# A change to a kernel

A Trainium2 kernel in Tile. Each change is traced through the code before it is run; then its result is given, and at the end why.

## The inputs

From the reference program:

~~~python
D_MODEL = 1024
BATCH = 1
SEQ = 512
DEPTH = 1
GRID_W = 64
N_HEADS = 8
HEAD_DIM = 64
ATTN_WIDTH = N_HEADS * HEAD_DIM
CONV_WIDTH = D_MODEL // 2
CONV_K = 3
WIN_ROWS_MAX = 8
WIN_COLS = 16
Q_COL_BLOCK = 16
KEY_COL_SPAN = 32
D_FF = 4 * D_MODEL
EPS = 1e-6
NEG_INF = -1e30
PROJ_SPLITS = [ATTN_WIDTH, ATTN_WIDTH, ATTN_WIDTH, CONV_WIDTH, CONV_WIDTH, CONV_WIDTH, D_MODEL]
PROJ_WIDTH = 3 * ATTN_WIDTH + 3 * CONV_WIDTH + 2 * D_MODEL
DEPTH_2 = 2
N_A_LAYERS = DEPTH_2 // 2
N_B_LAYERS = DEPTH_2 - N_A_LAYERS
D_FF_2 = 2816
RMS_EPS = 1e-6
RWKV_HEAD = 64
RWKV_HEADS = D_MODEL // RWKV_HEAD
DECAY_LORA = 64
AAA_LORA = 64
GATE_LORA = 128
GN_EPS = 64e-5
ATT_HEAD = 64
Q_HEADS = D_MODEL // ATT_HEAD
KV_HEADS = 4
GROUP = Q_HEADS // KV_HEADS
WINDOW = 128
BLOCK = 128
KV_WIDTH = KV_HEADS * ATT_HEAD
MASK_VALUE = -1e30
_drawn_inputs = setup_inputs
def setup_inputs(seed=0):
    out = dict(first_inputs(seed))
    for name, value in second_inputs(seed + 1).items():
        if name != "x":
            out[name + "_2"] = value
    return out
def setup_inputs(seed=0):
    import zlib
    import numpy as np
    out = dict(_drawn_inputs(seed))
    spreads = {}
    factors = {'q_norm_g': 8.0,
     'k_norm_g': 8.0,
     'rwkv_w1_2': 8.0,
     'rwkv_w2_2': 8.0,
     'rwkv_gn_b_2': 3.492,
     'attn_b_q_2': 8.0}
    for name, (base, spread) in spreads.items():
        noise = np.random.default_rng([zlib.crc32(name.encode()), seed]).standard_normal(out[name].shape)
        drawn = base * np.exp(spread * noise) if base else spread * noise
        out[name] = __import__('jax').numpy.asarray(drawn.astype(out[name].dtype))
    for name, factor in factors.items():
        out[name] = (out[name] * factor).astype(out[name].dtype)
    return out
~~~

## The kernel

This version passes the check below. Parts that the changes do not touch are left out, as marked.

~~~python
import bisect
import heapq
import math
from contextlib import ExitStack
import numpy as np
import concourse.bass as bass
import concourse.tile as tile
from concourse import mybir
from concourse._compat import with_exitstack
F32 = mybir.dt.float32
F32R = mybir.dt.float32r
I32 = mybir.dt.int32
AF = mybir.ActivationFunctionType
ALU = mybir.AluOpType
AX = mybir.AxisListType
PSUM = bass.MemoryType.PSUM
P = 128
T = 512
D = 1024
DC = D // P
NEG = -1e30
NA = 56
WARM = 6
BEFORE = 44
SLACKS = {"gn_task": 6.0, "prep": 2.5, "scan_task": 2.0}
GROUPS = ((0, 7), (7, 15), (15, 22))
BANKS = {"m": 4, "t": 4}
URGENT = {"task": 1000, "gn_task": 1000, "run": 1000}
_VEC = {}
def _vec_layout():
    col = 0
    for name, n in [
        ("norm1_g", 8), ("norm2_g", 8), ("norm_g", 96), ("conv_w", 12), ("qk_g", 2), ("mu", 48),
        ("a0", 8), ("k_a", 8), ("r_k", 8), ("gn_g", 8), ("gn_b", 8), ("kv_norm_g", 8),
        ("b_k", 2), ("b_q", 8), ("b_o", 8),
    ]:
        _VEC[name] = col
        col += n
    return col
NVEC = _vec_layout()
C_ID, C_ONES, C_BONES, C_UBLK, C_MA, C_SWA, C_SEL = 0, 128, 256, 384, 512, 640, 896
NCST = C_SEL + 1
R_KK, R_BV, R_SINK = 0, 1024, 1280
NROW = R_SINK + 16
class _Lane:
    def __init__(self):
        self.s, self.e = [], []
    def place(self, ready, dur):
        s, e = self.s, self.e
        i, t = bisect.bisect_right(e, ready), ready
        if i < len(s) and s[i] <= t:
            t, i = e[i], i + 1
        first, begin = i, t
        while i < len(s) and s[i] - t < dur:
            dur -= s[i] - t
            t, i = e[i], i + 1
        t += dur
        end = t
        if i > first or (first > 0 and e[first - 1] >= begin):
            if first > 0 and e[first - 1] >= begin:
                first -= 1
                begin = s[first]
            end = max(t, e[i - 1])
        s[first:i] = [begin]
        e[first:i] = [end]
        return t
class _Emit:
    SLACK = 1.1
    RINGS = {"wr": 3, "wh": 5, "wl": 5}
    def __init__(self):
        self.now, self.q, self.n, self.inside = 0.0, [], 0, False
        self.seq, self.begun = {}, set()
        self.last = self.hot = 0.0
        self.lanes = {k: _Lane() for k in ("act", "vt", "gp", "hw", "dma")}
        self.w, self.r, self.slot, self.ring, self.banks = {}, {}, {}, {}, {k: [] for k in BANKS}
        self.slots = None
        self.urgent = 0
        self.shape, self.pos = (128, 128), (0, 0)
    @staticmethod
    def keys(ap):
        name = ap.tensor.name
        width = ap.ap[0][0]
        if ap.space == bass.MemoryType.DRAM or width < 512:
            return [name]
        c0 = ap.offset % width
        c1 = c0 + sum((n - 1) * s for s, n in ap.ap[1:])
        return [(name, i) for i in range(c0 * 2 // width, c1 * 2 // width + 1)]
    def ready(self, aps):
        return max((self.w.get(k, 0.0) for ap in aps for k in self.keys(ap)), default=0.0)
    def avail(self, aps):
        return max((self.slot.get(ap.tensor.name, 0.0) if ap.space == PSUM else self.ready([ap]) for ap in aps), default=0.0)
    def new(self, ap, tag):
        name, t = ap.tensor.name, 0.0
        if tag in self.RINGS:
            ring = self.ring.setdefault(tag, [])
            if len(ring) >= self.RINGS[tag]:
                t = self.r.get(ring[-self.RINGS[tag]], 0.0)
            ring.append(name)
        elif tag in BANKS:
            banks = self.banks[tag]
            if len(banks) == BANKS[tag]:
                old = min(banks, key=lambda n: self.r.get(n, 1e9))
                t = self.r.get(old, 0.0)
                banks.remove(old)
            banks.append(name)
        elif tag == "a" and self.slots is not None and self.slots:
            t = heapq.heappop(self.slots)
        self.slot[name] = t
        for k in self.keys(ap):
            self.w[k] = t
    def free(self, tiles, n):
        if self.slots is not None:
            for t in [self.r.get(ap.tensor.name, 0.0) for ap in tiles] + [self.now] * n:
                heapq.heappush(self.slots, t)
    def gate(self, outs, t):
        return max([t] + [self.seq.get(ap.tensor.tag, 0.0) for ap in outs if self.is_new(ap)])
    @staticmethod
    def is_dram(ap):
        return ap.space == bass.MemoryType.DRAM
    def is_new(self, ap):
        return not self.is_dram(ap) and ap.tensor.name not in self.begun
    def begin(self, outs, t):
        for ap in outs:
            if self.is_new(ap):
                self.begun.add(ap.tensor.name)
                self.seq[ap.tensor.tag] = max(self.seq.get(ap.tensor.tag, 0.0), t)
    def done(self, outs, aps, t, lat):
        for ap in aps:
            n = ap.tensor.name
            self.r[n] = max(self.r.get(n, 0.0), t)
        for ap in outs:
            for k in self.keys(ap):
                self.w[k] = max(self.w.get(k, 0.0), t + lat) if self.is_dram(ap) else t + lat
    def op(self, eng, name, outs, ins):
        n = 1
        for d in (ins[0] if name == "tensor_reduce" else outs[0]).shape[1:]:
            n *= d
        small = sum(ap.shape[-1] == 1 for ap in ins[1:] if len(ap.shape) == 2)
        if eng == "act":
            dur = (0.05 if ins[0].space == PSUM else 0.094) + n / 1200.0 + 0.093 * small
        elif eng == "gp":
            dur = 0.14 + n * (0.0021 if name == "tensor_tensor" else 0.0002 if name == "memset" else 0.0035)
        else:
            fast = name == "memset" or (name in ("tensor_scalar", "tensor_copy") and ins[0].space != PSUM)
            dur = 0.07 + n / (1920.0 if fast else 960.0) + 0.06 * (small > 0)
        ready = self.gate(outs, self.ready(outs + ins))
        t = self.lanes[eng].place(ready, dur)
        if self.urgent:
            t = min(t, ready + dur + 0.2)
        self.begin(outs, t - dur)
        self.done(outs, outs + ins, t, 0.1)
    def dma(self, out, in_):
        n = 4
        for d in out.shape:
            n *= d
        t = self.lanes["hw"].place(self.gate([out], self.ready([in_] if self.is_dram(out) else [out, in_])), 0.46)
        self.begin([out], t - 0.46)
        t = self.lanes["dma"].place(t + 0.6, n / 340e3 + 0.05)
        self.done([out], [out, in_], t, 1.4)
    def tile_time(self, out, lhsT, dur):
        rows, cols = (ap.ap[0][1] for ap in (lhsT, out))
        shape = (64 if rows == 64 else 32 if rows <= 32 else 128, 64 if cols == 64 else 32 if cols <= 32 else 128)
        pos = (lhsT.offset // lhsT.ap[0][0], out.offset // out.ap[0][0])
        if shape != self.shape:
            dur += 0.09
        elif pos != self.pos:
            dur *= 0.5
        self.shape, self.pos = shape, pos
        return dur
    def pe(self, out, ins, dur):
        start = max(self.now, self.avail([out] + ins))
        if start > self.last + 2.0:
            self.hot = start
        if start < self.hot + 3.0:
            dur *= 2
        self.now = self.last = start + dur
        self.done([out], ins, self.now, 0.25)
    def spawn(self, gen):
        handle = {"done": False}
        self.n += 1
        heapq.heappush(self.q, (self.now, self.n, gen, handle))
        return handle
    def _one(self):
        due, _, gen, handle = heapq.heappop(self.q)
        self.now = max(self.now, due)
        self.urgent = URGENT.get(gen.__name__, 0)
        try:
            wait = next(gen)
        except StopIteration:
            handle["done"] = True
            return
        finally:
            self.urgent = 0
        if isinstance(wait, float):
            due = self.now + wait
        else:
            due = max(self.now, self.avail(wait) + (SLACKS.get(gen.__name__, self.SLACK) if isinstance(wait, tuple) else 0.0))
        self.n += 1
        heapq.heappush(self.q, (due, self.n, gen, handle))
    def need(self, *aps):
        if self.inside:
            return
        t = self.avail(aps)
        self.inside = True
        while self.q and self.q[0][0] <= max(t, self.now):
            self._one()
        self.inside = False
    def until(self, cond):
        assert not self.inside
        self.inside = True
        while not cond():
            self._one()
        self.inside = False
class _Engine:
    def __init__(self, em, tc, eng, name):
        self.em, self.tc, self.eng, self.name = em, tc, eng, name
    def __getattr__(self, op):
        fn = getattr(self.eng, op)
        def call(*args, **kw):
            named = [("out" if i == 0 else "in", v) for i, v in enumerate(args)] + list(kw.items())
            aps = [(k, v) for k, v in named if isinstance(v, bass.AP)]
            outs = [v for k, v in aps if k in ("out", "accum_out")]
            ins = [v for k, v in aps if k not in ("out", "accum_out")]
            if op == "dma_start":
                self.em.dma(outs[0], ins[0])
            else:
                self.em.op(self.name, op, outs, ins)
            if not self.em.urgent or op == "dma_start":
                return fn(*args, **kw)
            with self.tc.high_priority(offset=self.em.urgent):
                return fn(*args, **kw)
        return call
@with_exitstack
def tile_net(ctx: ExitStack, tc: tile.TileContext, a: dict, out: bass.AP, dbg=None, stop=None):
    nc = tc.nc
    dbg = dbg or {}
    cpool = ctx.enter_context(tc.tile_pool(name="cpool", bufs=1))
    apool = ctx.enter_context(tc.tile_pool(name="apool", bufs=NA))
    wpool = ctx.enter_context(tc.tile_pool(name="wpool", bufs=5))
    spool = ctx.enter_context(tc.tile_pool(name="spool", bufs=24))
    hpool = ctx.enter_context(tc.tile_pool(name="hpool", bufs=8))
    psum = ctx.enter_context(tc.tile_pool(name="psum", bufs=1, space=PSUM))
    dram = ctx.enter_context(tc.tile_pool(name="dram", bufs=1, space=bass.MemoryType.DRAM))
    uid = [0]
    def nm(s):
        uid[0] += 1
        return f"{s}{uid[0]}"
    live, peak = [0], [0]
    def A(dt=F32):
        live[0] += 1
        peak[0] = max(peak[0], live[0])
        t_ = apool.tile([P, T], dt, tag="a", name=nm("a"))
        em.new(t_, "a")
        return t_
    def free(*tiles, n=0):
        live[0] -= len(tiles) + n
        em.free(tiles, n)
    def room(n):
        return live[0] + n <= NA
    def S():
        return spool.tile([P, 64], F32, tag="s", name=nm("s"))
    def H():
        return HX()[:, 0:256]
    def HX():
        return hpool.tile([P, 260], F32, tag="h", name=nm("h"))
    def PS(side=None):
        tag = "t" if (em.inside if side is None else side) else "m"
        t_ = psum.tile([P, T], F32, tag=tag, name=nm(tag), bufs=BANKS[tag])
        em.new(t_, tag)
        return t_
    def dump(name, ap):
        if name in dbg:
            dma(out=dbg[name], in_=ap)
    em = _Emit()
    vt, gp, act = _Engine(em, tc, nc.vector, "vt"), _Engine(em, tc, nc.gpsimd, "gp"), _Engine(em, tc, nc.scalar, "act")
    dma = _Engine(em, tc, nc.sync, "sync").dma_start
    MUL, ADD, SUB, MAX = ALU.mult, ALU.add, ALU.subtract, ALU.max
    HALF = (slice(0, 256), slice(256, 512))
    FULL = slice(0, 512)
    cst = cpool.tile([P, NCST], F32, name="cst")
    vec = cpool.tile([P, NVEC], F32, name="vec")
    row = cpool.tile([P, NROW], F32, name="row")
    ident = cst[:, C_ID : C_ID + 128]
    ones = cst[:, C_ONES : C_ONES + 128]
    onecol = cst[:, C_ONES : C_ONES + 1]
    bones = cst[:, C_BONES : C_BONES + 128]
    ublk = cst[:, C_UBLK : C_UBLK + 128]
    mA = cst[:, C_MA : C_MA + 128]
    swam = cst[:, C_SWA : C_SWA + 256]
    def V(name, i=0):
        c = _VEC[name] + i
        return vec[:, c : c + 1]
    def mm(out_, lhsT, rhs, start=True, stop=True):
        nc.tensor.matmul(out_, lhsT=lhsT, rhs=rhs, start=start, stop=stop)
        n = 1
        for d in rhs.shape[1:]:
            n *= d
        m = lhsT.shape[-1]
        dur = 0.0025 + (max(n, 2 * m if m > 64 else m) if rhs.dtype == F32R else n * 4) / 2400.0
        em.pe(out_, [lhsT, rhs], em.tile_time(out_, lhsT, dur))
    def mm3(ps, sh, sl, mh, ml, start, stop):
        mm(ps, sh, mh, start, False)
        mm(ps, sh, ml, False, False)
        mm(ps, sl, mh, False, stop)
    def transpose(out_, in_):
        nc.tensor.transpose(out_, in_, ident[: in_.shape[0], : in_.shape[0]])
        em.pe(out_, [in_], em.tile_time(out_, in_, 0.11))
    def tt(eng, out_, in0, in1, op):
        eng.tensor_tensor(out=out_, in0=in0, in1=in1, op=op)
    def copy(out_, in_, scale=None):
        if scale is None:
            act.activation(out=out_, in_=in_, func=AF.Copy)
        else:
            act.activation(out=out_, in_=in_, func=AF.Copy, scale=scale)
    def wload(src, n, rows=P, eng=None):
        raw = wpool.tile([P, 1024], F32, tag="wr", name=nm("wr"), bufs=3)
        hi = wpool.tile([P, 1024], F32R, tag="wh", name=nm("wh"))
        lo = wpool.tile([P, 1024], F32R, tag="wl", name=nm("wl"))
        for t_, tag in ((raw, "wr"), (hi, "wh"), (lo, "wl")):
            em.new(t_, tag)
        dma(out=raw[:rows, :n], in_=src)
        copy(hi[:rows, :n], raw[:rows, :n])
        tt(eng or vt, lo[:rows, :n], raw[:rows, :n], hi[:rows, :n].bitcast(F32), SUB)
        return hi, lo
    def split_into(pair, src, cols=FULL, scale=None, eng=None):
        hi, lo = pair[0][:, cols], pair[1][:, cols]
        copy(hi, src, scale)
        if scale is None:
            tt(eng or vt, lo, src, hi.bitcast(F32), SUB)
        else:
            vt.scalar_tensor_tensor(out=lo, in0=src, scalar=scale, in1=hi.bitcast(F32), op0=MUL, op1=SUB)
    def pair():
        return A(F32R), A(F32R)
    def split(src, scale=None, eng=None):
        pr = pair()
        split_into(pr, src, FULL, scale, eng)
        return pr
    def gemm(ps, w, n, ks, xs, cols=FULL, first=None, last=None, eng=None):
        first, last = ks[0] if first is None else first, ks[1] - 1 if last is None else last
        hi, lo = wload(w[n, :, ks[0] * 128 : ks[1] * 128], (ks[1] - ks[0]) * 128, eng=eng)
        for k in range(*ks):
            sl = slice((k - ks[0]) * 128, (k - ks[0] + 1) * 128)
            em.need(ps[:, cols], hi[:, sl], lo[:, sl], xs[k][0][:, cols], xs[k][1][:, cols])
            mm3(ps[:, cols], hi[:, sl], lo[:, sl], xs[k][0][:, cols], xs[k][1][:, cols], k == first, k == last)
    def gemm_head(w, ns, xs, ready):
        pss = [PS() for _ in ns]
        ws = [wload(w[n], 1024) for n in ns]
        for hf in range(2):
            em.until(lambda: ready(hf))
            cols = HALF[hf]
            for k in range(DC):
                sl = slice(k * 128, (k + 1) * 128)
                for ps, (hi, lo) in zip(pss, ws):
                    em.need(ps[:, cols], hi[:, sl], lo[:, sl], xs[k][0][:, cols], xs[k][1][:, cols])
                    mm3(ps[:, cols], hi[:, sl], lo[:, sl], xs[k][0][:, cols], xs[k][1][:, cols], k == 0, k == DC - 1)
        return pss
# ... lines 357 to 370 left out
    def rsqrt_(y, v, tmp):
        vt.tensor_scalar(out=y.bitcast(I32), in0=v.bitcast(I32), scalar1=1, scalar2=None, op0=ALU.logical_shift_right)
        vt.tensor_scalar(out=y.bitcast(I32), in0=y.bitcast(I32), scalar1=-1.0, scalar2=float(0x5F3759DF), op0=MUL, op1=ADD)
        for _ in range(3):
            vt.scalar_tensor_tensor(out=tmp, in0=y, scalar=-0.5, in1=y, op0=MUL, op1=MUL)
            tt(vt, tmp, tmp, v, MUL)
            vt.scalar_tensor_tensor(out=y, in0=tmp, scalar=1.5, in1=y, op0=ADD, op1=MUL)
    class Stat:
        def __init__(self, eps=1e-6, pre=None, post=None):
            self.acc, self.rb, self.s = A(), None, S()
            self.y = self.s[:, 0:4]
            self.first, self.ready = [True, True], [False, False]
            self.eps, self.pre, self.post = eps, pre, post
        def add(self, src, cols=FULL, eng=None):
            hs = [hf for hf in range(2) if cols in (FULL, HALF[hf])]
            if self.first[hs[0]]:
                act.activation(out=self.acc[:, cols], in_=src, func=AF.Square)
                for hf in hs:
                    self.first[hf] = False
            else:
                q = A()
                act.activation(out=q[:, cols], in_=src, func=AF.Square)
                tt(eng or gp, self.acc[:, cols], self.acc[:, cols], q[:, cols], ADD)
                free(q)
        def task(self, hf, bcast=True):
# ... lines 396 to 412 left out
            if bcast:
                d = H()
                tt(vt, d.rearrange("p (j t) -> p j t", j=2), ident.unsqueeze(1).broadcast_to([P, 2, 128]),
                   y.unsqueeze(2).broadcast_to([P, 2, 128]), MUL)
                yield (d,)
                ps = PS()
                mm(ps[:, 0:256], ones, d)
                if self.rb is None:
                    self.rb = A()
                copy(self.rb[:, HALF[hf]], ps[:, 0:256])
            self.ready[hf] = True
        def all(self):
            return self.ready[0] and self.ready[1]
    def when(cond, fn):
        def g():
            while not cond():
                yield 0.25
            fn()
        return em.spawn(g())
    def attention(units, depth):
        state = {"next": 0, "busy": 0}
        def run(u):
            yield from u()
            state["busy"] -= 1
        while state["next"] < len(units) or state["busy"]:
            while state["busy"] < depth and state["next"] < len(units):
                em.spawn(run(units[state["next"]]))
                state["next"] += 1
                state["busy"] += 1
            yield 0.1
# ... lines 443 to 446 left out
    for _ in range(WARM):
        mm(ps[:, 0:256], t_[:, 0:128], t_)
    x, xs, wq = [], [], {}
    for c in range(DC):
        x.append(A())
        dma(out=x[c], in_=a["x"][:, c * T : (c + 1) * T])
        if c == 0:
            dma(out=vec, in_=a["vec"])
        for k, n in {0: ((0, 1), (1, 1)), 2: ((2, 2),), 4: ((4, 2),)}.get(c, ()):
            hi, lo = wload(a["w_qkv"][0][:, k * 512 : (k + n) * 512], n * 512)
            for i in range(n):
                wq[k + i] = (hi[:, i * 512 : (i + 1) * 512], lo[:, i * 512 : (i + 1) * 512])
        if c == 0:
            xs.append(split(x[0], V("norm1_g", 0)))
    dma(out=cst, in_=a["cst"])
    xs += [split(x[c], V("norm1_g", c)) for c in range(1, DC)]
    st = Stat()
    for c in range(DC):
        st.add(x[c], eng=vt if c % 2 else gp)
    for hf in range(2):
        em.spawn(st.task(hf))
    y1, y1s = st.y, []
    def squared():
        t_ = S()
        tt(vt, t_[:, 0:4], y1, y1, MUL)
        y1s.append(t_)
    when(st.all, squared)
    def qk_part(part, pss):
        raw, ss = [], S()
        for j in range(4):
# ... lines 477 to 481 left out
            vt.tensor_reduce(out=ss[:, 8 * j : 8 * j + 8], in_=sq.rearrange("p (h d) -> p h d", h=8), axis=AX.X, op=ADD)
        while not y1s:
            yield 0.25
        s2 = S()
        f, tmp, v = s2[:, 0:32], s2[:, 32:64], ss[:, 0:32]
        v3, f3 = (t_.rearrange("p (j h) -> p j h", j=4) for t_ in (v, f))
        tt(vt, v3, v3, y1s[0][:, 0:4].unsqueeze(2).broadcast_to([P, 4, 8]), MUL)
        vt.tensor_scalar(out=v, in0=v, scalar1=1.0 / 64, scalar2=1e-6, op0=MUL, op1=ADD)
        rsqrt_(f, v, tmp)
        vt.scalar_tensor_tensor(out=f3, in0=f3, scalar=0.125 if part == 0 else 1.0,
                                in1=y1.unsqueeze(2).broadcast_to([P, 4, 8]), op0=MUL, op1=MUL)
        for j in range(4):
            t3 = raw[j].rearrange("p (h d) -> p h d", h=8)
            tt(vt, t3, t3, f[:, 8 * j : 8 * j + 8].unsqueeze(2).broadcast_to([P, 8, 64]), MUL)
        for c in range(4):
            ps = PS()
# ... lines 498 to 528 left out
    VAR = (0, 1, 1, 2)
    ya = [None] * 4
    bias_t, po_t = {}, {}
    def na_unit(hp, j):
        HE = [(e, slice(64 * e, 64 * e + 64)) for e in range(2)]
        def unit():
            for hd in (2 * hp, 2 * hp + 1):
                if hd not in bias_t:
                    bias_t[hd] = bias_p.tile([P, 768], F32, tag="bias", name=nm("bias"))
# ... lines 538 to 574 left out
    with tc.tile_pool(name="bpool", bufs=4) as bias_p:
# ... lines 576 to 589 left out
            def tap(o, s, w):
                vt.scalar_tensor_tensor(out=cv[:, o[0] : o[1]], in0=z[:, s[0] : s[1]], scalar=w,
                                        in1=cv[:, o[0] : o[1]], op0=MUL, op1=ADD)
# ... lines 593 to 602 left out
    def rows_first(ap):
        return ap.rearrange("p (c r) -> p r c", r=8)
    def natural(ap):
        return ap.rearrange("p (r c) -> p r c", c=64)
# ... lines 607 to 630 left out
    class Entry:
        def __init__(self, gname=None, gidx=0):
            self.gname, self.gidx = gname, gidx
            self.xs = [pair() for _ in range(DC)] if gname else None
            self.st = Stat()
            self.n = [0, 0]
        def add(self, c, cols=FULL):
            if self.xs:
                split_into(self.xs[c], h[c][:, cols], cols, V(self.gname, self.gidx + c))
            self.st.add(h[c][:, cols], cols)
            for hf in range(2):
                if cols in (FULL, HALF[hf]):
                    self.n[hf] += 1
                    if self.n[hf] == DC:
                        em.spawn(self.st.task(hf))
        def full(self, hf):
            return self.n[hf] == DC
# ... lines 648 to 668 left out
        def mlp_hidden(j, ps):
            r = A()
            act.activation(out=r, in_=ps, func=AF.Relu)
            vt.scalar_tensor_tensor(out=r, in0=ps, scalar=0.0, in1=r, op0=MAX, op1=MUL)
            hid[j] = split(r, eng=gp)
# ... lines 674 to 689 left out
        def mlp_out(n, ps, cols):
            t_ = A()
            tt(vt, t_[:, cols], ps[:, cols], r2[:, cols], MUL)
            tt(vt, h[n][:, cols], t_[:, cols], h[n][:, cols], ADD)
            if gi == 3:
                en2.add(n, cols)
# ... lines 696 to 715 left out
    def post_norm(hf, o, so, gidx, on_h):
        yield from so.task(hf)
        cols = HALF[hf]
        for c in range(DC):
            oc = o[c] if o[c].shape[1] == 256 else o[c][:, cols]
            tt(gp if c % 4 == 3 else vt, oc, oc, so.rb[:, cols], MUL)
            vt.scalar_tensor_tensor(out=h[c][:, cols], in0=oc, scalar=V("norm_g", gidx + c),
                                    in1=h[c][:, cols], op0=MUL, op1=ADD)
            on_h(c, cols)
            if c % 2:
                yield 0.0
    class Finish:
        def __init__(self, h, en):
            self.h, self.en = h, en
            self.o, self.h_t = {}, {}
            em.spawn(self.turn())
        def turn(self):
            for j in range(4):
                while not self.en.full(j // 2):
                    yield 0.25
                for c in range(2):
                    ps, hs = PS(), self.h[4 * c : 4 * c + 4]
                    yield (ps, *hs)
                    for i in range(4):
                        transpose(ps[:, i * 128 : (i + 1) * 128], hs[i][:, j * 128 : (j + 1) * 128])
                    self.h_t[j, c] = A()
                    copy(self.h_t[j, c], ps)
        def group(self, lo_, hi_, hid, halves):
            def x_of(k, j):
                if lo_ == 0:
                    xh, xl, b = *hid[k], j
                else:
                    xh, xl, b = *halves[j // 2][k], j % 2
                return xh[:, b * 128 : (b + 1) * 128], xl[:, b * 128 : (b + 1) * 128]
# ... lines 750 to 764 left out
            def step(k, j):
                (xh, xl), (hi, lo) = x_of(k, j), ws[k]
                em.need(pss[j], xh, xl, hi, lo)
                mm3(pss[j], xh, xl, hi, lo, k == ks[0], k == ks[1] - 1)
            def load(k):
                n = min(2, ks[1] - k)
                hi, lo = wload(a["w_out_t"][c][:, k * 512 : (k + n) * 512], n * 512)
                for i in range(n):
                    ws[k + i] = hi[:, i * 512 : (i + 1) * 512], lo[:, i * 512 : (i + 1) * 512]
# ... lines 774 to 815 left out
    def ffn(layer, i, en, on_h=None, on_last=None):
# ... lines 817 to 825 left out
        for lo_, hi_ in GROUPS:
            hid, waits = {}, []
            def hidden(j, pg, pu):
# ... lines 829 to 834 left out
                def fn():
                    s_ = A()
                    tt(vt, s_, pg, st.rb, MUL)
                    act.activation(out=s_, in_=s_, func=AF.Silu)
                    tt(vt, s_, pu, s_, MUL)
                    if lo_ == 0:
                        split_into(hid[j], s_, eng=gp)
                    else:
                        for hf in range(2):
                            split_into(halves[hf][j], s_[:, HALF[hf]], slice(0, 256), eng=gp)
                if st.all():
                    fn()
                else:
                    waits.append(when(st.all, fn))
            js = list(range(lo_, hi_))
            if lo_ == 0:
# ... lines 851 to 854 left out
            for j in js:
                if j >= 3:
                    em.until(lambda: all(w_["done"] for w_ in waits))
                pg, pu = PS(), PS()
                gemm(pg, w_in, j, (0, 8), en.xs)
# ... lines 860 to 886 left out
    def spill(dst, t_):
        dma(out=dst, in_=t_)
    en_kv, en_f = None, None
    def on_h3(c, cols):
        nonlocal en_kv
        if en_kv is None:
            en_kv = Entry("kv_norm_g")
        en_kv.add(c, cols)
    hsp = dram.tile([DC, P, T], F32, name="hsp")
    lgd, kd_, kkd, vtd, bond = ({(q, j): dram.tile([P, T], F32, name=f"{n_}{q}{j}") for q in range(2) for j in range(4)}
                                for n_ in ("lg", "kt", "kkt", "vt", "bon"))
    rd, ad, gd = ([dram.tile([DC, P, 256], F32, name=f"{n_}{hf}") for hf in range(2)] for n_ in ("rd", "ad", "gd"))
    vd = [dram.tile([256, D], F32, name=f"vd{hf}") for hf in range(2)]
    def fetch(src):
        t_ = A()
        dma(out=t_, in_=src)
        return t_
    def fetch_q(d, q, j):
        t_ = A()
        dma(out=t_.rearrange("p (q t) -> p q t", q=4),
                          in_=d[j // 2][4 * q : 4 * q + 4, :, (j % 2) * 128 : (j % 2 + 1) * 128].rearrange("q p t -> p q t"))
        return t_
    def rwkv(on_h):
        nonlocal h
        live[0] = BEFORE
# ... lines 912 to 914 left out
        R_, W_, K_, V_, A_, G_ = range(6)
        LORA = {W_: ("w1", 64), A_: ("a1", 64), G_: ("g1", 128)}
        ORDER = [(0, K_), (0, W_), (0, A_), (0, R_), (0, V_), (0, G_), (1, K_), (1, W_), (1, A_), (1, R_), (1, V_), (1, G_)]
        LAST_A = [x for x in ORDER if x[0] == 0][-1]
        mixed = {x: [] for x in ORDER}
        made, used, flags = [0], [0], {}
        AHEAD = 8
        EARLY = 10
        MARGIN = [2]
        turn = [0]
        def alt():
            turn[0] += 1
            return gp if turn[0] % 2 else vt
# ... lines 928 to 963 left out
        def mix_task():
            for hf, i in ORDER:
                for c in range(DC):
                    while made[0] >= used[0] + (AHEAD if (hf, i) in ORDER[:4] else 8) or (hf, c) not in ud or not room(MARGIN[0]):
                        yield 0.25
                    mixed[hf, i].append(mix_chunk(i, c, hf))
                    made[0] += i not in LORA or c % 2
                    if hf == 1 and i == ORDER[-1][1]:
                        free(ud[1, c])
                    if hf == 0 and (hf, i) == LAST_A:
                        free(ud[0, c])
                    yield mixed[hf, i][max(c - 2, 0)]
# ... lines 976 to 980 left out
        em.slots = [0.0] * (NA - live[0])
        def take(hf, i, k):
            em.until(lambda: len(mixed[hf, i]) > k)
            return mixed[hf, i][k]
# ... lines 985 to 1000 left out
        def lora1(w, m, hf, i):
            ps = PS()
            for k in range(DC):
                x_ = take(hf, i, k)[0]
                w_ = w[k * m // 512][:, k * m % 512 : k * m % 512 + m]
                em.need(ps[:m, HW], w_, x_)
                mm(ps[:m, HW], w_, x_, k == 0, k == DC - 1)
                if k % 2:
                    used[0] += 1
                    free(x_)
            mixed[hf, i] = None
            return ps
        def kkrow(wh):
            return row[:, R_KK + 512 * wh : R_KK + 512 * wh + 512]
# ... lines 1015 to 1070 left out
        def load_raw(src, n, rows=P):
            ts = [A() for _ in range(0, n, 512)]
            for i, t_ in enumerate(ts):
                dma(out=t_[:rows, :], in_=src[:, 512 * i : 512 * i + 512])
            return ts
        def lora2(hf, w, rows, mid, done_):
            ws = load_raw(a[w], 1024, rows)
            for n in range(DC):
                p2 = PS()
                w_ = ws[n // 4][0:rows, (n % 4) * 128 : (n % 4 + 1) * 128]
                yield (p2, w_, mid)
                mm(p2[:, HW], w_, mid[0:rows, :])
                done_(n, p2)
            free(*ws)
        def a_task(hf, ps):
            x_ = A()
            mid = x_[:, HW]
            copy(mid[0:64, :], ps[0:64, HW])
            def fin(n, p2):
                t_ = H()
                act.activation(out=t_, in_=p2[:, HW], func=AF.Sigmoid, bias=V("a0", n))
                spill(ad[hf][n], t_)
            yield from lora2(hf, "a2", 64, mid, fin)
            free(x_)
            flags["a", hf] = True
        def g_task(hf, ps):
            x_ = A()
            mid = x_[:, HW]
            act.activation(out=mid, in_=ps[:, HW], func=AF.Sigmoid)
            def fin(n, p2):
                t_ = H()
                copy(t_, p2[:, HW])
                spill(gd[hf][n], t_)
            yield from lora2(hf, "g2", 128, mid, fin)
            free(x_)
            flags["g", hf] = True
# ... lines 1107 to 1123 left out
        E, ARB, BKN, TT, PC, F = {}, {}, {}, {}, {}, {}
        done = {"prep": -1, "scan": [-1, -1], "z": [-1, -1]}
        fsc = [dram.tile([2, 32, 1024], F32, name=f"fsc{j}") for j in range(4)]
        xsc = [dram.tile([2, 8, 128, 64], F32, name=f"xsc{j}") for j in range(4)]
# ... lines 1128 to 1133 left out
        def prep(q, j):
# ... lines 1135 to 1153 left out
            def tv(t_, pr, c, x0=0, x1=64):
                return t_.rearrange("p (q c t) -> p q c t", q=4, c=2)[pr, :, c, x0:x1]
# ... lines 1156 to 1159 left out
            for c in range(2):
# ... lines 1161 to 1176 left out
                for p in range(4):
                    for e in range(2):
                        pr = slice(64 * e, 64 * e + 64)
                        mm(pas[e][:, p * 128 : (p + 1) * 128], bk[pr, p * 128 : (p + 1) * 128], E[q, e, cg][pr, p * 128 : (p + 1) * 128])
                for e in range(2):
                    pr, qr = slice(64 * e, 64 * e + 64), slice(64 - 64 * e, 128 - 64 * e)
                    ee = E[q, e, cg]
                    p4 = pas[e].rearrange("p (q f) -> p q f", q=4)
                    copy(f4[pr, c], p4[pr, :, 0:64])
                    tt(vt, rb4[pr, c], p4[pr, :, 64:128], mA[pr, 64:128].unsqueeze(1).broadcast_to([64, 4, 64]), MUL)
                    tt(vt, ee.rearrange("p (q f) -> p q f", q=4)[qr], p4[qr], mA[qr].unsqueeze(1).broadcast_to([64, 4, 128]), MUL)
                pn = PS()
                for p in range(4):
# ... lines 1190 to 1204 left out
            free(r_, k2)
            prepped[0] += 1
            if prepped[0] % 2 == 0:
                em.spawn(inverse(j))
            em.spawn(bonus(q, j, rk))
        def bonus(q, j, rk):
            while not flags.get(("v", j // 2, q)):
                yield 0.3
            vT = fetch(vtd[q, j])
            yield [vT, rk]
            pbn = PS()
            yield (pbn, rk)
            mm(pbn, bones, rk)
            tt(vt, vT, pbn, vT, MUL)
            spill(bond[q, j], vT)
            free(vT, rk)
        def inverse(j):
            at = ipool.tile([P, 1024], F32, tag="iat", name=nm("iat"))
            X = A()
            for w in range(2):
                dma(out=at[64 * w : 64 * w + 64, :], in_=fsc[j].rearrange("b u f -> (b u) f"))
            gp.memset(X, 0.0)
            for w in range(2):
                gp.memset(X[64 * w : 64 * w + 64, w:T:34], 1.0)
            yield [at, X]
            X4, A4 = X.rearrange("u (k i) -> u k i", i=32), at.rearrange("u (k i) -> u k i", k=32)
            for i in range(31):
                m, r = 31 - i, i // 2 + 1
                sh = [P, r, m]
                tmp = H()
                o = tmp[:, 0 : r * m].rearrange("u (k i) -> u k i", i=m)
                xo = X4[:, 0:r, i + 1 : 32]
                tt(gp, o, X4[:, 0:r, i : i + 1].broadcast_to(sh), A4[:, i : i + 1, i + 1 : 32].broadcast_to(sh), MUL)
                tt(gp, xo, xo, o, ADD)
                if i % 2:
                    yield [xo,]
            xd = xsc[j].rearrange("q u (e b k w) (c i) -> b w c (q u e) k i", e=2, b=2, w=2, c=2)
            for w in range(2):
                for b in range(2):
                    p0 = 64 * w + 32 * b
                    dma(out=xd[b, w, b], in_=X4[p0 : p0 + 32])
            free(X)
            tiles = []
            for q in range(2):
                t_ = A()
                dma(out=t_.rearrange("p (u i) -> p u i", u=8), in_=xsc[j][q].rearrange("u p i -> p u i"))
                tiles.append(t_)
            RA, RB = ([slice(64 * e + o_, 64 * e + o_ + 32) for e in range(2)] for o_ in (0, 32))
            UE = [(u, e, slice(u * 32, u * 32 + 32)) for u in range(8) for e in range(2)]
            for q in range(2):
                t_, f = tiles[q], F.pop((q, j))
                t8 = t_.rearrange("p (u i) -> p u i", u=8)
                pt = PS()
                yield (pt, t_)
                for u, e, cs in UE:
                    mm(pt[RA[e], cs], t8[RA[e], u, 0:32], ident[RA[e], RA[e]])
                t11 = H()
                for e in range(2):
                    copy(t11[RA[e], :], pt[RA[e], 0:256])
                pg = PS()
                yield (pg, t11)
                for u, e, cs in UE:
                    mm(pg[RB[e], cs], f[RA[e], u * 64 + 32 : u * 64 + 64], t11[RA[e], cs])
                g_ = H()
                for e in range(2):
                    copy(g_[RB[e], :], pg[RB[e], 0:256])
                pw = PS()
                yield (pw, g_)
                for u, e, cs in UE:
                    mm(pw[RA[e], cs], g_[RB[e], cs], t8[RB[e], u, 32:64])
                for e in range(2):
                    copy(t8[RA[e], :, 32:64], pw[RA[e], 0:256].rearrange("p (u i) -> p u i", u=8))
                TT[q, j] = t_
                free(f)
        prepped, scanned = [0], [0]
        def prep_task():
            for n in range(8):
                j, q = n // 2, n % 2
                hf = j // 2
                while not all(flags.get(n_) for n_ in (("k", hf, q), ("lg", hf), ("a", hf), ("r", hf, q))):
                    yield 0.3
                while n >= prepped[0] + 2 or not room(12):
                    yield 0.3
                em.spawn(prep(q, j))
                yield 0.3
        zq = {}
        def gn_task(q, j, py):
            while ("g", j // 2) not in flags:
                yield 0.3
            bon, gg = fetch(bond[q, j]), fetch_q(gd, q, j)
            yn = A()
# ... lines 1296 to 1302 left out
            vt.tensor_scalar(out=mean, in0=mean, scalar1=1.0 / 64, scalar2=None, op0=MUL)
            tt(gp, y3, y3, mean.unsqueeze(2).broadcast_to([P, 8, 64]), SUB)
            sq = A()
            act.activation(out=sq, in_=yn, func=AF.Square)
            vt.tensor_reduce(out=v, in_=sq.rearrange("p (h d) -> p h d", h=8), axis=AX.X, op=ADD)
            vt.tensor_scalar(out=v, in0=v, scalar1=1.0 / 64, scalar2=64e-5, op0=MUL, op1=ADD)
            rsqrt_(f, v, tmp)
            tt(gp, y3, y3, f.unsqueeze(2).broadcast_to([P, 8, 64]), MUL)
            pt = PS()
            yield (pt, yn)
# ... lines 1313 to 1332 left out
        Y = {}
        def scan_task(q):
            snat = py = None
            def SV():
                return ipool.tile([P, T], F32, tag="sv", name=nm("sv"), bufs=7)
# ... lines 1338 to 1399 left out
                def yo(e, p):
                    return py[e][par * 64 : par * 64 + 64, p * 64 : p * 64 + 64]
# ... lines 1402 to 1436 left out
        def post(hf, o, hs, so):
            yield from so.task(hf)
            for c in range(DC):
                tt(gp if c % 4 == 3 else vt, o[c], o[c], so.rb[:, HALF[hf]], MUL)
                vt.scalar_tensor_tensor(out=hs[c], in0=o[c], scalar=V("norm_g", 24 + c), in1=hs[c], op0=MUL, op1=ADD)
                dma(out=hs1[c, :, HALF[hf]], in_=hs[c])
                hv[hf].add(c, hs[c])
                if c % 2:
                    free(o[c], hs[c])
                    yield 0.0
# ... lines 1447 to 1505 left out
    hs1 = dram.tile([DC, P, T], F32, name="hs1")
    HW = slice(0, 256)
    class Half:
        def __init__(self, st, hf, gidx):
            self.st, self.hf, self.gidx, self.xs = st, hf, gidx, []
        def add(self, c, src):
            x_ = A(F32R)
            self.xs.append((x_[:, HW], x_[:, 256:512]))
            split_into(self.xs[c], src, HW, V("norm_g", self.gidx + c))
            self.st.add(src, HALF[self.hf])
            if self.full():
                em.spawn(self.st.task(self.hf))
        def full(self):
            return len(self.xs) == DC
# ... lines 1520 to 1524 left out
        o, hid, tiles = ([], []), ({}, {}), []
# ... lines 1526 to 1536 left out
            def hidden(hf, ps):
                def fn():
                    s_, x_ = H(), A(F32R)
                    tt(vt, s_, ps[:, HW], st.rb[:, HALF[hf]], MUL)
                    act.activation(out=s_, in_=s_, func=AF.Silu)
                    tt(vt, s_, ps[:, 256:512], s_, MUL)
                    hid[hf][j] = (x_[:, HW], x_[:, 256:512])
                    split_into(hid[hf][j], s_, HW, eng=gp)
                return when(lambda: st.ready[hf], fn)
# ... lines 1546 to 1559 left out
        def group_in(gi, hfs):
            ws = []
            for j in range(*groups[gi]):
                ws += rows_in(j, hfs)
                if len(ws) > 2:
                    em.until(lambda: all(w_["done"] for w_ in ws[:-2]))
                yield None
            em.until(lambda: all(w_["done"] for w_ in ws))
# ... lines 1568 to 1584 left out
    with tc.tile_pool(name="ipool", bufs=1) as ipool:
        mixing = rwkv(on_h3)
        ffn(0, 0, en, en_r.add, on_last=lambda: next(mixing))
        for _ in mixing:
# ... lines 1589 to 1592 left out
    kvpool = ctx.enter_context(tc.tile_pool(name="kvpool", bufs=1))
# ... lines 1594 to 1607 left out
    for n in range(2):
# ... lines 1609 to 1611 left out
        for e in range(2):
# ... lines 1613 to 1615 left out
            kd.append(tuple(kvpool.tile([P, T], F32R, name=nm("kd")) for _ in range(2)))
            split_into(kd[-1], d)
    for j in range(4):
        t_ = kvpool.tile([P, 256], F32, name=nm("vsh"))
# ... lines 1620 to 1623 left out
    def on_h4(c, cols):
        nonlocal en_a
        if en_a is None:
            en_a = Entry("norm_g", 48 + 16)
        en_a.add(c, cols)
# ... lines 1629 to 1636 left out
    HP = (slice(0, 64), slice(64, 128))
    def q_out(n, ps):
        def fn():
            t_, lo = A(), A(F32R)
            tt(vt, t_, ps, en_a.st.rb, MUL)
            act.activation(out=t_, in_=t_, func=AF.Identity, scale=0.125, bias=bq[:, n : n + 1])
            qts[n] = pair()
            for e in range(2):
                hi = qts[n][e][HP[e], :]
                copy(hi, t_[HP[e], :])
                tt(gp, lo[HP[e], :], t_[HP[e], :], hi.bitcast(F32), SUB)
                dma(out=qts[n][e][HP[1 - e], :].bitcast(F32), in_=lo[HP[e], :].bitcast(F32))
            q_ready[n] = True
# ... lines 1650 to 1726 left out
    same = (i[:, None] // 64) == (i[None, :] // 64)
# ... lines 1728 to 1750 left out
def _wt(w):
    k, n = w.shape
    return np.ascontiguousarray(w.reshape(k // 128, 128, n // 128, 128).transpose(2, 1, 0, 3).reshape(n // 128, 128, k))
def _wn(w, ncol=512):
    k, n = w.shape
    return np.ascontiguousarray(w.reshape(k // 128, 128, n // ncol, ncol).transpose(2, 1, 0, 3).reshape(n // ncol, 128, -1))
def _cols(v):
    return v.reshape(-1, 128).T
# ... lines 1759 to 1765 left out
    def put(name, arr):
        c = _cols(arr)
        vec[:, _VEC[name] : _VEC[name] + c.shape[1]] = c
# ... lines 1769 to 1817 left out
def unpack(o):
    return np.ascontiguousarray(o.reshape(P, 4, D).transpose(1, 0, 2).reshape(1, T, D))
def kernel(**inputs):
# ... lines 1821 to 1825 left out
    arrays, aps = {}, {}
    for name, arr in packed.items():
        arrays[f"in_{name}_dram"] = arr
        aps[name] = nc.dram_tensor(f"in_{name}_dram", arr.shape, F32, kind="ExternalInput").ap()
    out = nc.dram_tensor("out_0_dram", (P, DC * T), F32, kind="ExternalOutput").ap()
# ... lines 1831 to 1835 left out
~~~

## The check

Each version is built for the chip and then run in the instruction-level simulator with its race detector on. The run must end, and the outputs must be finite and agree with the reference within bounds. A version can fail by a data race, a semaphore race, a deadlock, NaN or inf, wrong values, a read of memory that it has not written, or a refusal by the build. The simulator fills memory that was never written with NaN and refuses most reads of bytes that still belong to an earlier tile. Tile gives a tile its slot at its first write; tiles of one tag take their slots in the order in which the code first writes them, while other ready work may be reordered; a deadlock over slots is found when the kernel is built.

## Change 1, to the kernel above

~~~diff
--- before.py
+++ after.py
@@ -21,6 +21,7 @@
 NEG = -1e30
 NA = 56
 WARM = 6
+WARMED = 40.0
 BEFORE = 44
 SLACKS = {"gn_task": 6.0, "prep": 2.5, "scan_task": 2.0}
 GROUPS = ((0, 7), (7, 15), (15, 22))
@@ -76,6 +77,7 @@
         self.slots = None
         self.urgent = 0
         self.shape, self.pos = (128, 128), (0, 0)
+        self.filler, self.bank, self.opened = None, None, set()
     @staticmethod
     def keys(ap):
         name = ap.tensor.name
@@ -137,18 +139,19 @@
             n *= d
         small = sum(ap.shape[-1] == 1 for ap in ins[1:] if len(ap.shape) == 2)
         if eng == "act":
-            dur = (0.05 if ins[0].space == PSUM else 0.094) + n / 1200.0 + 0.093 * small
+            dur = (0.05 if ins[0].space == PSUM else 0.094) + max(n, 32) / 1200.0 + 0.093 * small
         elif eng == "gp":
-            dur = 0.14 + n * (0.0021 if name == "tensor_tensor" else 0.0002 if name == "memset" else 0.0035)
+            dur = 0.2 + n * (0.0026 if name == "tensor_tensor" else 0.0002 if name == "memset" else 0.0035)
         else:
             fast = name == "memset" or (name in ("tensor_scalar", "tensor_copy") and ins[0].space != PSUM)
-            dur = 0.07 + n / (1920.0 if fast else 960.0) + 0.06 * (small > 0)
+            slow = n < 1024 and not fast and all(ap.space != PSUM for ap in outs + ins)
+            dur = max(0.12, 0.07 + n / (1920.0 if fast else 560.0 if slow and len(ins) > 2 else 780.0 if slow else 960.0) + 0.06 * (small > 0))
         ready = self.gate(outs, self.ready(outs + ins))
         t = self.lanes[eng].place(ready, dur)
         if self.urgent:
             t = min(t, ready + dur + 0.2)
         self.begin(outs, t - dur)
-        self.done(outs, outs + ins, t, 0.1)
+        self.done(outs, outs + ins, t, 0.2)
     def dma(self, out, in_):
         n = 4
         for d in out.shape:
@@ -174,14 +177,22 @@
         if start < self.hot + 3.0:
             dur *= 2
         self.now = self.last = start + dur
+        self.opened.add((out.tensor.name, out.offset))
         self.done([out], ins, self.now, 0.25)
+    def fill(self, ap, until):
+        ap = ap if ap is not None else self.bank
+        if self.filler is None or ap is None or self.now < WARMED:
+            return
+        while until - self.now > 0.25 and self.slot.get(ap.tensor.name, 0.0) <= self.now:
+            self.filler(ap, (ap.tensor.name, ap.offset) not in self.opened)
     def spawn(self, gen):
         handle = {"done": False}
         self.n += 1
-        heapq.heappush(self.q, (self.now, self.n, gen, handle))
+        heapq.heappush(self.q, (self.now, self.n, gen, handle, None))
         return handle
     def _one(self):
-        due, _, gen, handle = heapq.heappop(self.q)
+        due, _, gen, handle, bank = heapq.heappop(self.q)
+        self.fill(bank, due)
         self.now = max(self.now, due)
         self.urgent = URGENT.get(gen.__name__, 0)
         try:
@@ -195,16 +206,21 @@
             due = self.now + wait
         else:
             due = max(self.now, self.avail(wait) + (SLACKS.get(gen.__name__, self.SLACK) if isinstance(wait, tuple) else 0.0))
+        bank = None
+        if isinstance(wait, tuple):
+            bank = next((ap for ap in wait if ap.space == PSUM and len(ap.shape) == 2), None)
         self.n += 1
-        heapq.heappush(self.q, (due, self.n, gen, handle))
+        heapq.heappush(self.q, (due, self.n, gen, handle, bank))
     def need(self, *aps):
         if self.inside:
             return
         t = self.avail(aps)
         self.inside = True
+        self.bank = aps[0] if aps[0].space == PSUM else None
         while self.q and self.q[0][0] <= max(t, self.now):
             self._one()
-        self.inside = False
+        self.fill(None, t)
+        self.inside, self.bank = False, None
     def until(self, cond):
         assert not self.inside
         self.inside = True
@@ -296,15 +312,20 @@
         for d in rhs.shape[1:]:
             n *= d
         m = lhsT.shape[-1]
-        dur = 0.0025 + (max(n, 2 * m if m > 64 else m) if rhs.dtype == F32R else n * 4) / 2400.0
+        dur = 0.0134 * (1 if rhs.dtype == F32R else 2) + (max(n, 2 * m if m > 64 else m) if rhs.dtype == F32R else n * 4) / 2400.0
         em.pe(out_, [lhsT, rhs], em.tile_time(out_, lhsT, dur))
+    def zero_product(out_, start):
+        n = min(128, out_.shape[-1])
+        mm(out_[:, 0:n], cst[:, C_SEL : C_SEL + 1].broadcast_to([P, out_.shape[0]]), ones[:, 0:n], start, start)
+        if start:
+            em.opened.discard((out_.tensor.name, out_.offset))
     def mm3(ps, sh, sl, mh, ml, start, stop):
         mm(ps, sh, mh, start, False)
         mm(ps, sh, ml, False, False)
         mm(ps, sl, mh, False, stop)
     def transpose(out_, in_):
         nc.tensor.transpose(out_, in_, ident[: in_.shape[0], : in_.shape[0]])
-        em.pe(out_, [in_], em.tile_time(out_, in_, 0.11))
+        em.pe(out_, [in_], em.tile_time(out_, in_, 0.22))
     def tt(eng, out_, in0, in1, op):
         eng.tensor_tensor(out=out_, in0=in0, in1=in1, op=op)
     def copy(out_, in_, scale=None):
@@ -459,6 +480,7 @@
         if c == 0:
             xs.append(split(x[0], V("norm1_g", 0)))
     dma(out=cst, in_=a["cst"])
+    em.filler = zero_product
     xs += [split(x[c], V("norm1_g", c)) for c in range(1, DC)]
     st = Stat()
     for c in range(DC):
@@ -1219,6 +1241,8 @@
             spill(bond[q, j], vT)
             free(vT, rk)
         def inverse(j):
+            while inverted[0] < j:
+                yield 0.3
             at = ipool.tile([P, 1024], F32, tag="iat", name=nm("iat"))
             X = A()
             for w in range(2):
@@ -1238,6 +1262,7 @@
                 tt(gp, xo, xo, o, ADD)
                 if i % 2:
                     yield [xo,]
+            inverted[0] += 1
             xd = xsc[j].rearrange("q u (e b k w) (c i) -> b w c (q u e) k i", e=2, b=2, w=2, c=2)
             for w in range(2):
                 for b in range(2):
@@ -1276,14 +1301,14 @@
                     copy(t8[RA[e], :, 32:64], pw[RA[e], 0:256].rearrange("p (u i) -> p u i", u=8))
                 TT[q, j] = t_
                 free(f)
-        prepped, scanned = [0], [0]
+        prepped, scanned, inverted = [0], [0], [0]
         def prep_task():
             for n in range(8):
                 j, q = n // 2, n % 2
                 hf = j // 2
                 while not all(flags.get(n_) for n_ in (("k", hf, q), ("lg", hf), ("a", hf), ("r", hf, q))):
                     yield 0.3
-                while n >= prepped[0] + 2 or not room(12):
+                while n >= prepped[0] + 2 or not room(15):
                     yield 0.3
                 em.spawn(prep(q, j))
                 yield 0.3
~~~

### Trace

1. The hunks in order.
- `WARMED = 40.0`: a model time before which no filler is issued.
- `_Emit.__init__`: adds `filler`, `bank` and the set `opened`.
- `op`: new duration estimates, with latency 0.1 becoming 0.2. This moves emission order.
- `pe`: records `(out.tensor.name, out.offset)` in `opened`. `fill` is new and emits filler matmuls into a PSUM tile.
- `spawn`/`_one`: heap entries grow to five fields, and `bank` is the first 2-D PSUM operand of a tuple wait.
- `need`: sets `self.bank` and calls `fill` at the end.
- `mm`/`transpose`: estimates only. `zero_product` is new: a matmul with stationary `cst[:, C_SEL : C_SEL + 1]` broadcast and moving `ones[:, 0:n]`.
- `em.filler = zero_product` comes after the `cst` DMA.
- `inverse`: serialised by `inverted`, one list element.
- `prep_task`: `room(12)` becomes `room(15)`.

2. Heap shape. `spawn` pushes `(now, n, gen, handle, None)`, `_one` pops five names, and the re-push writes five. `self.n` is unique, so no comparison reaches a generator or an AP. `need` and `until` read only `self.q[0][0]` or nothing. This is consistent.

3. Operands of `zero_product`. The stationary is [128, M] with a zero step on the free dimension, and dim 0 steps one row of `cst`. The offset 896 // 897 gives partition 0, so `tile_time` sees position 0. The moving operand is `ones[:, 0:n]`, n ≤ 128. The output is `out_[:, 0:n]`, at most 128 fp32 columns in one bank. For `lora1`, `ps[:m, HW]` with m = 64 gives M = 64. Both inputs are fp32 in SBUF and the output is fp32 PSUM, which is what a matmul takes. Start partitions come from `out_` itself.

4. Who writes the operands? `dma(out=cst, in_=a["cst"])` fills all NCST = 897 columns, column 896 included, and the filler is installed on the next line. Tile orders reads of `cst` after that DMA, so no unwritten read follows. Is column 896 zero? `_consts` is left out. Only its width, one column, is printed. The function's name states that the product is zero, but the value cannot be confirmed from printed lines. A nonzero column would give F.

5. Does a filler damage an accumulation? Take `gemm` at k = 0 with `need(ps[:, cols], ...)`. The key is not in `opened`, so `start=True, stop=True`: zero is written, then the key is discarded. Then `mm3` at k = 0 starts with `start=True` and overwrites it. Result right.
At k = 1 the key is present, so the filler has `start=False`. The Trainium skill's PSUM page states that such a matmul adds where the written bit is set. The bits of columns 0 to 127 of the region were set by k = 0, so zero is added.
At k = 7 the same holds, and the last `mm` follows with stop. No `need` for that region follows its last product.

6. Half regions in `gemm_head`. With hf = 0, k = 0..7 finish at columns 0:256. With hf = 1 the key has offset 256 and is unopened. The filler's start clears the bits of the whole bank, but half 0's data stay, since only bits are cleared, and half 0 takes no more products. The real k = 0 start has the same effect on bits. Closed by the loop order, `hf` outside `k`. If two pss are alternated, they are different tiles and so different banks.

7. Could a filler use a tile whose bits were cleared after it was opened? That needs several blocks with starts in one bank, then another fill on the base offset. In `inverse`, `yield (pt, t_)`, `yield (pg, t11)` and `yield (pw, g_)` each come just after `PS()`, before any block. The filler writes columns 0:128 of all 128 partitions, and the blocks' own starts overwrite what they cover. Copies read only covered rows, `pt[RA[e], 0:256]` with 8 blocks of 32 columns. `turn`, `lora2` and `bonus` likewise yield on a fresh tile. The printed lines of `scan_task` show `py` written in blocks; its tuple yields are left out, as are those of `na_unit` and `sw_unit`. A partly written block tile named by a yield there could be overwritten with zeros in columns 0 to 127. It remains open, with no printed instance.

8. Loop end in `fill`. Each filler advances `now` by about 0.0268 + 512/2400 = 0.24, halved at worst on a position change or doubled cold. `until` is a finite due time. The loop stops within 0.25 of it, or at once when the tile's slot time is later than `now`. It terminates.

9. Slots. Does the filler change the order of first writes in tag `m` or `t`? In `_one` the popped task's own `bank` is filled just before that task resumes to write it, so `t` order is that of the pops. In `need`, `self.bank` is the main tile about to be written. Tasks run with `inside` True and, by default, draw `t`, not `m`. So `m` order is unchanged. One doubt: `new` can set slot 0.0 for a bank whose old tile has no read emitted, so the filler can come before that evacuation in code. The evacuation runs on ScalarE or VectorE. If it waits on a statistic's PE product emitted later, that product uses tag `t`, and ready work may pass a filler that waits for its slot. No cycle follows from these lines.

10. `until` leaves `bank` None, so with a task whose wait is a float, `fill` returns. `self.bank` is reset at the end of `need`, so no stale tile is filled.

11. PSUM conflicts. Fillers are PE writes to a tile not yet evacuated. Evacuations follow the last product, and Tile orders engines on one bank. For the reused slot, the release depends on all accessors, filler included. No race.

12. `inverse` order. `inverted`, `prepped` and `scanned` are assigned in `rwkv` before `prep_task` can spawn anything. inverse(0): `0 < 0` is false, so it runs, and after i = 30 `inverted` is 1. inverse(1) then proceeds; inverse(3) waits for 3. While waiting nothing is held: `at` and `X` are created after the loop. The increment comes after the last gpsimd step and before the DMAs, so nothing downstream is needed to advance it. It would hang only if `prep` completions came out of order, making inverse(1) spawn in place of inverse(0). With two preps in flight that order rests on timing. Both run the same body, spawned in order, so in-order completion is likely but not proved.

13. `room(15)` admits a prep at live ≤ 41 instead of 44. That is safer for the 56 slots, but stalls if live stays at 42 to 44 with nothing else freeing. Mixed chunks are freed as `lora1` consumes them, and `free(r_, k2)`, `free(X)` and `free(f)` run in tasks that do not wait on a later prep. Stalling is not shown; the full count cannot be formed from printed lines. The new estimates shift the emission of all tasks, so a slot deadlock found at build is the leading residual risk.

14. Weighing. No printed line gives a certain fault. The riskiest new access is the `start=False` filler into an open group. It closes by the key test `(ap.tensor.name, ap.offset) not in self.opened` with the bits set by the group's first product. Remaining risks in order: a slot deadlock or stall from shifted emission (D), then a block-wise tile filled in unseen tasks or a nonzero column 896 (F). The forecast is a pass with moderate confidence.

Verdict before the run: it passes the check (chance of passing: 64 in 100).

### Result

The version passed the check.

## Why change 1 passed

A near version deadlocked:

~~~text
DeadlockException: Deadlock detected!
Tile iat1875_10521 (needed by I-10523, InstDMACopy from kernel.py::245) is waiting for a slot of tag 'iat' of pool 'ipool' (bufs=1); all of that tag's slots are held by iat1725_9953.
Tile wh2099_11583 (needed by I-11586, InstActivation from kernel.py::245) is waiting for a slot of tag 'wh' of pool 'wpool' (bufs=5); all of that tag's slots are held by wh1961_10843, wh2046_11229, wh2058_11310, wh2083_11454, wh2090_11508.
Tile wr2169_11983 (needed by I-11986, InstDMACopy from kernel.py::245) is waiting for a slot of tag 'wr' of pool 'wpool' (bufs=3); all of that tag's slots are held by wr2098_11582, wr2142_11855, wr2156_11921.
[cut]
~~~

From that version to this one:

~~~diff
--- before.py
+++ after.py
@@ -1242,4 +1242,6 @@
             free(vT, rk)
         def inverse(j):
+            while inverted[0] < j:
+                yield 0.3
             at = ipool.tile([P, 1024], F32, tag="iat", name=nm("iat"))
             X = A()
@@ -1261,4 +1263,5 @@
                 if i % 2:
                     yield [xo,]
+            inverted[0] += 1
             xd = xsc[j].rearrange("q u (e b k w) (c i) -> b w c (q u e) k i", e=2, b=2, w=2, c=2)
             for w in range(2):
@@ -1299,5 +1302,5 @@
                 TT[q, j] = t_
                 free(f)
-        prepped, scanned = [0], [0]
+        prepped, scanned, inverted = [0], [0], [0]
         def prep_task():
             for n in range(8):
~~~

The fragile place is tag `iat`. `at` comes from `ipool`, opened with `bufs=1`, and the emitter never models its slot, since no `em.new` is called for it. In the near version two `inverse` tasks could interleave in code order. The second wrote its `at` by DMA while the first still had steps reading its own.

The message shows the wait: iat1875_10521, needed by I-10523, waits for the one slot, held by iat1725_9953. The check's stated rule is that tiles of one tag are first written in code order. A likely cycle, not named in the cut message, runs through tag `h`. The second task's `tmp = H()` is written by a product that reads the waiting `at`. A later `tmp` of the first task comes after it in that order, and the first `at` is not released until its own remaining products have run. The full `wh` (5) and `wr` (3) rings are likely consequences.

`while inverted[0] < j:` stands before `at` is allocated. `inverted[0] += 1` stands after i = 30, the last read of `A4`. So every reader of one `at` is emitted before the next one's first write, and the slot can come free. The near deadlock was found at build, so no program reached a chip. The pass is the simulator's.

The trace in hindsight. The outcome was right, but for an incomplete reason: step 12 weighed `inverted` only as a source of hangs and never met the one-slot `iat` ring that it protects. Step 14 kept slot deadlock as a general risk, blamed on shifted estimates. Steps 5 and 6 do close the filler's use of open and half-filled banks.

Step 13 is false in "run in tasks that do not wait on a later prep": `inverse(j)` frees both `F` tiles of its pair and is spawned only once `prepped[0]` is even, so the first tile's `free(f)` waits on the second prep. For the same reason step 12 is false in "While waiting nothing is held": `at` and `X` are not yet made, but the pair's two `F` tiles stay live until the waiting `inverse(j)` reaches its `free(f)`.

Steps 4 and 7 rested on left-out lines (column 896, unseen yields). The pass settles them for this run's values, and shows no out-of-order spawn or stall under `room(15)`.

To carry over. When generator tasks that share a tag with `bufs=1` can interleave, check that every read of one task's tile is emitted before the next task's first write, and that the counter ordering them rises only after the last read.
